# A change to a kernel

A Trainium2 kernel in raw Bass. Each change is traced through the code before it is run; then its result is given, and at the end why.

## The inputs

From the reference program:

~~~python
D_MODEL = 1024
BATCH = 1
SEQ = 256
DEPTH = 2
CHUNK = 64
N_MIXERS = 2
MLSTM_HEADS = 4
MLSTM_DK = 128
MLSTM_DV = 256
CONV_W = 4
POOL_WINDOWS = (2, 4, 8, 16)
POOL_GROUPS = 4
POOL_GW = D_MODEL // POOL_GROUPS
MEM_LEN = 256
XATTN_HEADS = 4
XATTN_HD = D_MODEL // XATTN_HEADS
D_FF = 4 * D_MODEL
N_A = (DEPTH + 1) // 2
N_B = DEPTH // 2
ALPHA = (2 * DEPTH) ** 0.25
BETA = (8 * DEPTH) ** -0.25
LN_EPS = 1e-5
DEPTH_2 = 1
N_DIFF_HEADS = 4
DIFF_HEAD_DIM = 64
DIFF_WIDTH = N_DIFF_HEADS * 2 * DIFF_HEAD_DIM
N_MLA_HEADS = 4
MLA_NOPE_DIM = 128
MLA_ROPE_DIM = 64
MLA_QK_DIM = MLA_NOPE_DIM + MLA_ROPE_DIM
MLA_V_DIM = 128
MLA_Q_RANK = 384
MLA_KV_RANK = 256
MLA_WIDTH = N_MLA_HEADS * MLA_V_DIM
MIX_WIDTH = DIFF_WIDTH + MLA_WIDTH
IN_WIDTH = 3 * DIFF_WIDTH + MLA_Q_RANK + MLA_KV_RANK + MLA_ROPE_DIM
IN_SPLITS = [DIFF_WIDTH, 2 * DIFF_WIDTH, 3 * DIFF_WIDTH,
             3 * DIFF_WIDTH + MLA_Q_RANK, 3 * DIFF_WIDTH + MLA_Q_RANK + MLA_KV_RANK]
N_MOD = 6
EPS = 1e-6
def setup_inputs(seed=0):
    out = dict(first_inputs(seed))
    for name, value in second_inputs(seed + 1).items():
        if name != "x":
            out[name + "_2"] = value
    return out
def setup_inputs(seed=0):
    import zlib
    import numpy as np
    out = dict(_drawn_inputs(seed))
    spreads = {}
    factors = {'mlstm_norm_g': 8.0,
     'pool_scale': 8.0,
     'mlp_b1': 6.071,
     'mlp_b2': 3.276,
     'lambda_q1_2': 3.104,
     'g_q_lat_2': 4.933}
    for name, (base, spread) in spreads.items():
        noise = np.random.default_rng([zlib.crc32(name.encode()), seed]).standard_normal(out[name].shape)
        drawn = base * np.exp(spread * noise) if base else spread * noise
        out[name] = __import__('jax').numpy.asarray(drawn.astype(out[name].dtype))
    for name, factor in factors.items():
        out[name] = (out[name] * factor).astype(out[name].dtype)
    return out
~~~

## The kernel

This version passes the check below. Parts that the changes do not touch are left out, as marked.

~~~python
import math
from contextlib import ExitStack
import numpy as np
import concourse.bass as bass
from concourse import mybir
F32 = mybir.dt.float32
F32R = mybir.dt.float32r
ACT = mybir.ActivationFunctionType
ALU = mybir.AluOpType
AX = mybir.AxisListType.X
ALPHA = 4 ** 0.25
LN_EPS = 1e-5
EPS = 1e-6
NEG = -1e30
NR = 4
NS = 4
CH = 2048
# ... lines 18 to 25 left out
        self.sem, self.at, self.n = sem, {}, 0
    def add(self, key):
        self.n += 1
        assert self.at.setdefault(key, self.n) == self.n, key
        return self.sem
# ... lines 31 to 36 left out
    def add(self):
        self.n += 1
        return self.sem
# ... lines 40 to 42 left out
    def then_inc(self, sem, by=1):
        return self
    def __getattr__(self, name):
        return lambda *a, **k: self
def chunk_list(I):
    out = []
    def rows(w, k0, nk, c0, c1):
        return w[k0 * 128:(k0 + nk) * 128, c0:c1].rearrange("(k p) c -> p k c", p=128)
    def add(name, src, a, b):
        out.append((name, src, a, b))
# ... lines 53 to 56 left out
        for kh in range(2):
# ... lines 58 to 61 left out
        for kh in range(2):
# ... lines 63 to 66 left out
    for i in range(2):
# ... lines 68 to 73 left out
        for j in range(18):
            if j < 16:
                add(("w1", i, j), rows(I["mlp_w1"][i], 0, 8, 256 * j, 256 * j + 256), 8, 256)
            if j > 1:
                add(("w2", i, j - 2), rows(I["mlp_w2"][i], 2 * j - 4, 2, 0, 1024), 2, 1024)
            if 2 <= j < 14:
# ... lines 80 to 89 stand in the diff
    dqk(0)
    dqk(2)
    dv(0)
    dqk(1)
    dv(1)
# ... lines 95 to 117 left out
def build_program(nc, I, out):
    ctx = ExitStack()
    with ctx:
        def sb(name, shape, dt=F32):
            return ctx.enter_context(nc.sbuf_tensor(name, shape, dt))
        def sem(name):
            return ctx.enter_context(nc.semaphore(name))
# ... lines 125 to 128 left out
        RAW = [sb(f"raw{i}", [128, CH]) for i in range(NR)]
# ... lines 130 to 133 left out
        S = sb("S", [128, 8, 256])
        XH = sb("XH", [128, 8, 256], F32R)
        XL = sb("XL", [128, 8, 256], F32R)
        KV = sb("KV", [128, 4096])
        FHT = sb("FHT", [128, 1280], F32R)
        FLT = sb("FLT", [128, 1280], F32R)
        AR = sb("AR", [128, 8800])
# ... lines 141 to 144 left out
        PC = sb("PC", [128, 278])
        SM = sb("SM", [128, 352])
        BN = sb("BN", [128, 2, 16])
        YB = [ctx.enter_context(nc.psum_tensor(f"YB{i}", [128, 512], F32)) for i in range(4)]
        WB = [ctx.enter_context(nc.psum_tensor(f"WB{i}", [128, 512], F32)) for i in range(4)]
        sm_at = {}
        def cols(key, n):
            if key not in sm_at:
                a = max((b for _, b in sm_at.values()), default=0)
                sm_at[key] = (a, a + n)
                assert a + n <= 352
            a, b = sm_at[key]
            return SM[:, a:b]
        halves = lambda w: w.rearrange("p (f c) -> p f c", f=2)
# ... lines 159 to 186 left out
        MOD = AR[:, 0:6144]
        ONE = TMP[:, 2048:2176]
        MC = cols("mc", 32)
        GB = AR[:, 6144:8192].rearrange("p (n c) -> p n c", n=2)
# ... lines 191 to 197 stand in the diff
        PTS = [Uf[:, 1536:1920], AR[:, 5504:5888]]
        OTS = [w.rearrange("p (t c) -> p t c", t=2) for w in (AR[:, 5888:6144], BV[1][:, 384:640])]
        E2 = [[Uf[:, 768 * n + 384 * m:768 * n + 384 * m + 384] for m in range(2)] for n in range(2)]
        CS = AR[:, 8192:8704].rearrange("p (n c) -> p n c", n=2)
# ... lines 202 to 208 stand in the diff
        LKH, LKL = (w[:, 768:1280].rearrange("p (k c) -> p k c", k=2) for w in (FHT, FLT))
        RT = Sf[:, 0:256].rearrange("p (t c) -> p t c", t=2)
        RA = Sf[:, 256:384].rearrange("p (n t c) -> p n t c", n=2, t=2)
# ... lines 212 to 215 left out
        JX = {"mix": [KV[:, 2048:3072], KV[:, 3072:4096]]}
        JX["ffn"] = JX["out"] = [AR[:, 0:1024], AR[:, 1024:2048]]
        SG = [AR[:, 1024 * n:1024 * n + 512] for n in range(2)]
        SU = [AR[:, 1024 * n + 512:1024 * n + 1024] for n in range(2)]
        chunks = chunk_list(I)
        mms = [n for n, c in enumerate(chunks) if c[0][0] not in ("ada", "pool")]
# ... lines 222 to 228 stand in the diff
        d_x = [sem(f"in_x{t}") for t in range(2)]
        d_bv = [sem(f"in_bv{n}") for n in range(2)]
        w_hi, w_lo, w_ada, w_pool = (count(n) for n in "w_hi w_lo w_ada w_pool".split())
        pe_turn, pe_front, pe_mlstm, pe_rows, pe_xa, pe_mlp, pe_pool, pe_mod, pe_mix, pe_ffn = (
            count("pe_" + n) for n in "turn front mlstm rows xa mlp pool mod mix ffn".split())
        act_front, act_mlstm, act_y, act_ln, act_xa, act_mlp, act_pool, act_mod, act_mix, act_ffn = (
            count("act_" + n) for n in "front mlstm y ln xa mlp pool mod mix ffn".split())
        dve_zero, dve_front, dve_mlstm, dve_y, dve_ln, dve_xa, dve_mlp, dve_mod, dve_mix, dve_ffn = (
            count("dve_" + n) for n in "zero front mlstm y ln xa mlp mod mix ffn".split())
        po_front, po_mlstm, po_ln, po_mod, po_mix = (
            count("po_" + n) for n in "front mlstm ln mod mix".split())
        act_own, dve_own, po_own = (sem(n + "_own") for n in ("act", "dve", "po"))
        def tensor(e):
            used, holder = [0], [None] * 4
            def bank(key):
                i = used[0] % 4
                used[0] += 1
                if holder[i] is not None:
                    e.wait_ge(*freed.get(holder[i], (dve_own, 1)))
                holder[i] = key
                bank_of[key] = WB[i]
                return WB[i]
            def fm(m, a, b, off, o, xh=XH, xl=XL, hi=None, lo=None):
                H, L = WH[m % NS], WL[m % NS]
                at = lambda k: slice(k * b + off, k * b + off + 128)
# ... lines 254 to 266 left out
            def tm(m, a, b, c0, c1, o, t, k0, start, stop, xh=XH, xl=XL, hi=None, lo=None, pick=None, amid=None):
                tk = slice(128 * t, 128 * t + 128)
                pick = pick or (lambda w, k: w[:, k * b + c0:k * b + c1])
                H, L = WH[m % NS], WL[m % NS]
                e.wait_ge(*w_hi[m])
                for k in range(a):
                    if hi:
                        hi(k)
                    e.matmul(o, xh[:, k0 + k, tk], pick(H, k), start=start and k == 0, stop=False)
                if amid:
                    amid()
                e.wait_ge(*w_lo[m])
                for k in range(a):
                    e.matmul(o, xh[:, k0 + k, tk], pick(L, k), start=False, stop=False)
                for k in range(a):
                    if lo:
                        lo(k)
                    f = e.matmul(o, xl[:, k0 + k, tk], pick(H, k), start=False, stop=stop and k == a - 1)
                return f
            def rows(stage, j, names, xs, first, last, free=None, amid=None):
                ms = [M[n] for n in names]
                for t in range(2):
                    order = [(nb, n) for nb in range(2) for n in range(len(ms))]
                    if t == 0:
                        order.sort(key=lambda x: x[1])
                    for i, (nb, n) in enumerate(order):
                        m, (xh, xl, k0, hi, lo) = ms[n], xs[n]
                        if free and n == 0:
                            e.wait_ge(*free(t, nb))
                        if amid and t == 1 and i == 3:
                            amid()
                        f = tm(m, 2, 1024, 512 * nb, 512 * nb + 512, YB[2 * t + nb][:, :], t, k0,
                               first and n == 0, last and n == len(ms) - 1, xh, xl,
                               hi and nb == 0 and (lambda k: hi(t, k)), lo and nb == 0 and (lambda k: lo(t, k)))
                        if last and n == len(ms) - 1:
                            f.then_inc(pe_rows.add((stage, t, nb)))
                if not last:
                    f.then_inc(pe_rows.add((stage, j)))
                for m in ms:
                    ends[m] = pe_rows[(stage, 1, 1) if last else (stage, j)]
            def pair(s, names, cnt, free):
                ms = [M[n] for n in names]
# ... lines 309 to 316 left out
                def first(n, t):
                    hi = ln_hi(s, t) if n == 0 else None
# ... lines 319 to 360 left out
            for j in range(4):
                m, W = M["in", j], bank(("in", j))
                for f in range(2):
                    p = fm(m, 8, 256, 128 * f, W[:, 256 * f:256 * f + 256],
                           hi=x_hi if j == f == 0 else None, lo=x_lo if j == f == 0 else None)
# ... lines 366 to 414 left out
            def keys(j):
                m, W = M["mk", j], bank(("mk", j))
                for f in range(2):
                    p = fm(m, 8, 256, 128 * f, W[:, 256 * f:256 * f + 256],
                           hi=mt_hi if j == f == 0 else None, lo=mt_lo if j == f == 0 else None)
# ... lines 420 to 432 left out
            def head_c(h):
# ... lines 434 to 436 left out
                for t in range(2):
                    Y = YB[(2 * h + t) % 4]
# ... lines 439 to 481 left out
            def ln_hi(s, t, k0=0):
                def wait(k):
                    k = k0 + k
                    if by_row(s):
                        if k % 4 == 0:
                            e.wait_ge(*act_ln["hi", s, t, k // 4])
                    elif k % 2 == 0:
                        e.wait_ge(*(dve_ln if on_dve(t, k // 2) else act_ln)["hi", s, t, k // 2])
                return wait
            def ln_lo(s, t, k0=0):
                n = 4 if by_row(s) else 2
                def wait(k):
                    if (k0 + k) % n == 0:
                        e.wait_ge(*dve_ln["lo", s, t, (k0 + k) // n])
                return wait
            rows("wout", 2, [("wout", 2), ("wout", 3)], [y(2), y(3)], False, True, amid=lambda: ln_turn("00", 0, 0))
            ln_turn("00", 0, 1)
            def xattn(i, s, after):
# ... lines 500 to 538 left out
                def free(t, nb):
# ... lines 540 to 562 left out
            def mlp(i, s, also=None):
# ... lines 564 to 566 left out
                def free(t, nb):
# ... lines 568 to 627 left out
            def modulation(part):
                if part == 0:
                    e.wait_ge(*w_ada[N["ada", 7, 2]])
# ... lines 631 to 635 left out
                                 start=True, stop=True)
                if part == 3:
                    p.then_inc(pe_mod.add("mc"))
# ... lines 639 to 670 stand in the diff
                if kh == 0:
                    p.then_inc(pe_mix.add(("dv", "half")))
                ends[m] = pe_mix["dv", "half" if kh == 0 else 1]
            def dqk(j):
                m, W = M["dqk", j], bank(("dqk", j))
                for f in range(2):
                    p = fm(m, 8, 256, 128 * f, W[:, 256 * f:256 * f + 256])
                p.then_inc(pe_mix.add(("dqk", j)))
                ends[m] = pe_mix["dqk", j]
            def latents(_):
                for t in range(2):
                    e.wait_ge(*dve_mix["kl", t])
                    turn(("lk", t), lambda k: KL[:, t, 128 * k:128 * k + 128], range(2), pe_turn)
                for t in range(2):
                    e.wait_ge(*dve_mix["ql", t])
                    turn(("lq", t), lambda k: QL[:, t, 128 * k:128 * k + 128], range(3), pe_turn)
            def rope_key(_):
# ... lines 688 to 691 left out
                p.then_inc(pe_mix.add("kpe"))
            def q_up(j):
                m = M["qup", j]
                for g in range(2):
                    W = bank(("qup", j, g))
                    for f in range(2):
                        new = j == g == f == 0
                        p = fm(m, 3, 512, 256 * g + 128 * f, W[:, 256 * f:256 * f + 256], LQH, LQL,
                               (lambda k: e.wait_ge(*act_mix["lq", 1])) if new else None,
                               (lambda k: e.wait_ge(*dve_mix["lq", 1])) if new else None)
                    p.then_inc(pe_mix.add(("qup", j, g)))
                ends[m] = pe_mix["qup", j, 1]
            def kv_up(_):
                m = M["kvup",]
                for g in range(2):
                    W = bank(("kup", g))
                    for f in range(2):
                        new = g == f == 0
                        p = fm(m, 2, 1024, 256 * (2 * g + f), W[:, 256 * f:256 * f + 256], LKH, LKL,
                               (lambda k: e.wait_ge(*act_mix["lk", 1])) if new else None,
                               (lambda k: e.wait_ge(*dve_mix["lk", 1])) if new else None)
                    p.then_inc(pe_mix.add(("kup", g)))
                for t in range(2):
                    W = bank(("vup", t))
                    p = tm(m, 2, 1024, 0, 0, W[:, :].rearrange("p (h c) -> p h c", h=4), t, 0, True, True, LKH, LKL,
                           pick=lambda w, k: w[:, 0:2048].rearrange(
                               "p (k h c) -> p k h c", k=2, h=4)[:, k, :, 128:256])
                    p.then_inc(pe_mix.add(("vup", t)))
                ends[m] = pe_mix["vup", 1]
            def diff_s(h):
# ... lines 722 to 732 stand in the diff
                e.wait_ge(*dve_mix[done, h])
                for b in range(3):
                    p = e.transpose(W[:, 128 * b:128 * b + 128], E2[h % 2][0][:, 128 * b:128 * b + 128], IDN[:, :])
                p.then_inc(pe_mix.add(("pt",) + key))
            def diff_t(h):
                turn_p(("d", h), h, "e")
            def diff_v(h):
                W, P = bank(("do", h)), PTS[h % 2]
                e.wait_ge(*act_mix["pt", "d", h])
                e.wait_ge(*act_mix["dv", 1])
# ... lines 743 to 745 left out
                e.matmul(W[:, 128:256], P[:, 256:384], DV[:, 1, hs], start=False, stop=True
                         ).then_inc(pe_mix.add(("do", h)))
            def diff_o(h):
                W, OT = bank(("dt", h)), OTS[h % 2]
                e.wait_ge(*dve_mix["ot", h])
                for t in range(2):
# ... lines 752 to 758 stand in the diff
                    e.wait_ge(*act_mix["kpe"])
# ... lines 760 to 766 stand in the diff
            def mla_v(h):
                W, P = bank(("mo", h)), PTS[h % 2]
                e.wait_ge(*act_mix["pt", "m", h])
                hs = slice(128 * h, 128 * h + 128)
                e.matmul(W[:, 0:128], V2[:, 0, hs], P[:, 0:128], start=True, stop=True)
                e.matmul(W[:, 128:256], V2[:, 0, hs], P[:, 128:256], start=True, stop=False)
                e.matmul(W[:, 128:256], V2[:, 1, hs], P[:, 256:384], start=False, stop=True
                         ).then_inc(pe_mix.add(("mo", h)))
            def xo(b):
                if b < 2:
                    hi = lambda t, k: e.wait_ge(*act_mix["xd", b])
                    lo = lambda t, k: e.wait_ge(*dve_mix["xd", b])
                else:
                    hi = lambda t, k: e.wait_ge(*act_mix["mo", 2 * b - 4 + k])
                    lo = lambda t, k: e.wait_ge(*dve_mix["mo", 2 * b - 4 + k])
                return XH, XL, 2 * b, hi, lo
# ... lines 783 to 796 stand in the diff
                if f in steps:
                    steps[f](int(n))
            rows("wout2", 4, [("wout2", 1), ("wout2", 3)], [xo(1), xo(3)], False, True, amid=lambda: ln_turn("ffn", 0, 0))
            ln_turn("ffn", 0, 1)
            def up(name, j):
                m, W = M[name, j], bank((name, j))
# ... lines 803 to 806 left out
            def down(js):
                def free(t, nb):
                    return dve_mix["gated", 1, nb] if t else dve_ffn["u", 0] if nb else act_ffn["g", 0]
                rows("down", js[0], [("down", n) for n in js],
                     [(halves(FH[n % 2]), halves(FL[n % 2]), 0, lambda t, k, n=n: e.wait_ge(*act_ffn["h", n]),
# ... lines 812 to 824 left out
        def scalar(e):
            at, steps_ = [0], Steps(act_own)
            def hi_to(m):
                while at[0] < len(mms) and at[0] <= m:
                    k = at[0]
                    at[0] += 1
                    n = mms[k]
                    name, _, a, b = chunks[n]
                    raw, w = RAW[n % NR], WH[k % NS]
                    e.wait_ge(*landed(n))
                    if k >= NS:
                        e.wait_ge(*ends.get(k - NS, (act_own, 1)))
                    if name[0] == "qup":
                        for o, s in qup_parts(w, raw):
                            f = e.copy(o, s)
                    else:
                        f = e.copy(w[:, 0:a * b], raw[:, 0:a * b])
                    f.then_inc(w_hi.add(k))
# ... lines 843 to 919 left out
            def head_c(h):
                for t in range(2):
                    Y, w = YB[(2 * h + t) % 4], cols(("hc", h, t), 4)
# ... lines 923 to 943 left out
            def y_blocks(q):
                for t in range(2):
                    W = bank_of.get(("y", t, q), WB[0])
                    e.wait_ge(*pe_turn["y", t, q])
                    for n in range(4):
                        k = 4 * q + n
                        f = e.activation((XH[:, k] if q else YH[:, k])[:, 128 * t:128 * t + 128],
                                         W[:, 128 * n:128 * n + 128], ACT.Identity,
                                         scale=PC[:, C_NG + k:C_NG + k + 1])
# ... lines 953 to 955 left out
            y_blocks(0)
            mem_values(1)
# ... lines 958 to 964 stand in the diff
                        if on_dve(t, q):
                            continue
                        W = bank_of.get(("ln", s, t, q), WB[0])
                        e.wait_ge(*pe_turn["ln", s, t, q])
                        for n, k in enumerate((2 * q, 2 * q + 1)):
                            f = e.activation(S[:, k, tk], W[:, 128 * n:128 * n + 128], ACT.Identity,
                                             bias=b(k), scale=g(k))
                        f.then_inc(act_ln.add(("s", s, t, q)))
                        freed["ln", s, t, q] = act_ln["s", s, t, q]
# ... lines 974 to 979 stand in the diff
                s = f"{i}{j}"
                for t in range(2):
                    for h in range(2):
                        W = bank_of.get(("ln", s, t, h), WB[0])
                        e.wait_ge(*pe_turn["ln", s, t, h])
                        e.copy(XH[:, 4 * h:4 * h + 4, 128 * t:128 * t + 128],
                               W[:, :].rearrange("p (k c) -> p k c", k=4)).then_inc(act_ln.add(("hi", s, t, h)))
                    if t == 0:
                        hi_to(m)
            def pair_out(names, cnt, i):
                for n, name in enumerate(names):
                    hi_to(M[name] + 3)
                    e.wait_ge(*{"wq": pe_xa, "w1": pe_mlp}[name[0]][("pair",) + name])
                    e.copy(CT[n], YB[n][:, :]).then_inc(cnt.add(("ct", i, n)))
# ... lines 994 to 1045 left out
            def mlp(i, R0):
                pair_out([("w1", i, 0), ("w1", i, 1)], act_mlp, i)
                for j in range(16):
# ... lines 1049 to 1067 left out
                    e.copy(FH[j % 2], RS).then_inc(act_mlp.add(("h", i, j)))
# ... lines 1069 to 1073 left out
            for t in range(2):
                tk = slice(128 * t, 128 * t + 128)
                for g in range(4):
                    e.wait_ge(*pe_pool[t, g])
                    W = bank_of.get(("pool", g), WB[0])
                    e.copy(S[:, 2 * g:2 * g + 2, tk], halves(W[:, :])[:, :, tk]).then_inc(act_pool.add((t, g)))
# ... lines 1080 to 1083 left out
            mlp(1, KV)
            def rms_half(s, t, h):
                cs = slice(512 * h, 512 * h + 512)
                e.activation(JX[s][t][:, cs], X[:, t, cs], ACT.Square, scale=1 / 32, accum_out=cols(("rms", s, t), 4)[:, h:h + 1]
                             ).then_inc(act_ln.add(("ms", s, t, h)))
# ... lines 1089 to 1110 stand in the diff
                    e.wait_ge(*act_mix["kl", t])
                e.activation(V2[:, t, 0:n], W[:, 0:n], ACT.Square, accum_out=w[:, 0:1]).then_inc(act_mix.add((name, t)))
            def dqk(j):
                hi_to(M["dqk", j] + 3)
                W = bank_of.get(("dqk", j), WB[0])
                e.wait_ge(*pe_mix["dqk", j])
# ... lines 1117 to 1124 stand in the diff
                hi_to(M["dv", kh] + 3)
                if kh == 1:
                    for t in range(2):
                        e.wait_ge(*pe_mix["dv", t])
                        e.copy(DV[:, t, :], YB[t][:, :]).then_inc(act_mix.add(("dv", t)))
            def minus_lambda(_):
                e.wait_ge(*dve_mix["lam1"])
                e.activation(LAM[:, 0:2], LAM[:, 0:2], ACT.Exp).then_inc(act_mix.add("lam"))
            def latents(_):
                for name, n, H, c in (("lk", 2, LKH, C_GK), ("lq", 3, LQH, C_GQ)):
                    for t in range(2):
                        W = bank_of.get((name, t), WB[0])
                        e.wait_ge(*pe_turn[name, t])
                        for k in range(n):
                            f = e.activation(H[:, k, 128 * t:128 * t + 128], W[:, 128 * k:128 * k + 128], ACT.Identity,
                                             scale=PC[:, c + k:c + k + 1])
                        f.then_inc(act_mix.add((name, t)))
# ... lines 1142 to 1150 stand in the diff
                W = bank_of.get(("qup", j, 0), WB[0])
                e.wait_ge(*pe_mix["qup", j, 0])
                e.copy(QN[:, 2 * j:2 * j + 2, :], halves(W[:, :])).then_inc(act_mix.add(("qn", j)))
                freed["qup", j, 0] = act_mix["qn", j]
            def kv_up(_):
                hi_to(M["kvup",] + 3)
                for g in range(2):
                    W = bank_of.get(("kup", g), WB[0])
                    e.wait_ge(*pe_mix["kup", g])
                    e.copy(KN[:, 2 * g:2 * g + 2, :], halves(W[:, :])).then_inc(act_mix.add(("kup", g)))
                    freed["kup", g] = act_mix["kup", g]
                e.wait_ge(*dve_mix["ql", 1])
                for t in range(2):
                    W = bank_of.get(("vup", t), WB[0])
                    e.wait_ge(*pe_mix["vup", t])
                    e.copy(V2[:, t, :], W[:, :]).then_inc(act_mix.add(("vup", t)))
                    freed["vup", t] = act_mix["vup", t]
            def softmax(E, w, c, key):
                e.wait_ge(*dve_mix[("max",) + key])
                e.activation(E[:, 0:128], E[:, 0:128], ACT.Exp, bias=w[:, c:c + 1], accum_out=w[:, c + 2:c + 3])
                e.activation(E[:, 128:384], E[:, 128:384], ACT.Exp, bias=w[:, c + 1:c + 2],
                             accum_out=w[:, c + 3:c + 4]).then_inc(act_mix.add(("exp",) + key))
# ... lines 1173 to 1189 left out
            def diff_v(h):
                W, w, OT = bank_of.get(("do", h), WB[0]), cols(("do", h), 4), OTS[h % 2]
                e.wait_ge(*pe_mix["do", h])
                if h > 1:
                    e.wait_ge(*pe_mix["dt", h - 2])
# ... lines 1195 to 1203 left out
            def mla_v(h):
                W = bank_of.get(("mo", h), WB[0])
                e.wait_ge(*pe_mix["mo", h])
                e.copy(XH[:, 4 + h, :], W[:, 0:256]).then_inc(act_mix.add(("mo", h)))
            def merged(b):
                e.wait_ge(*dve_mix["om", 2 * b])
                e.wait_ge(*dve_mix["om", 2 * b + 1])
                e.wait_ge(*pe_mix["dqk", 3])
# ... lines 1212 to 1221 stand in the diff
            for f, n in MIXER:
                if f in steps:
                    steps[f](int(n))
            hi_to(M["wout2", 1] + 3)
# ... lines 1226 to 1271 left out
        def vector(e):
            at, steps_ = [0, 0], Steps(dve_own)
            def step(f):
                f.then_inc(steps_.add())
                e.wait_ge(*steps_.now())
            def lo_to(m):
                while at[0] < len(chunks) and at[1] <= m:
                    n = at[0]
                    at[0] += 1
                    name, _, a, b = chunks[n]
                    raw = RAW[n % NR]
                    if name[0] == "ada":
                        _, k, c = name
# ... lines 1285 to 1415 left out
            def head_c(h):
                for t in range(2):
                    Y, w = YB[(2 * h + t) % 4], cols(("hc", h, t), 4)
# ... lines 1419 to 1475 left out
                e.tensor_copy(XH[:, 2 * q:2 * q + 2, tk], S[:, 2 * q:2 * q + 2, tk]).then_inc(dve_ln.add(("hi", s, t, q)))
            def rms_low(s, t, q):
                tk = slice(128 * t, 128 * t + 128)
                e.wait_ge(*(dve_ln if on_dve(t, q) else act_ln)["hi", s, t, q])
                e.tensor_tensor(XL[:, 2 * q:2 * q + 2, tk], S[:, 2 * q:2 * q + 2, tk],
                                XH[:, 2 * q:2 * q + 2, tk].bitcast(F32), ALU.subtract
                                ).then_inc(dve_ln.add(("lo", s, t, q)))
# ... lines 1483 to 1500 left out
            class Norm:
# ... lines 1502 to 1505 left out
                def head(self, t, h):
                    s, cs = self.s, slice(512 * h, 512 * h + 512)
                    e.wait_ge(*self.x_in(t, h))
                    e.wait_ge(*pe_rows[self.rows, t, h])
                    e.scalar_tensor_tensor(U[:, t, cs], X[:, t, cs], ALPHA, YB[2 * t + h][:, :], ALU.mult, ALU.add
                                           ).then_inc(dve_ln.add(("u", s, t, h)))
                    e.wait_ge(*dve_ln["u", s, t, h])
                    e.bn_stats(BN[:, t, 6 * h:6 * h + 6], U[:, t, cs]).then_inc(steps_.add())
                    if h == 1:
                        e.wait_ge(*steps_.now())
                        step(e.bn_aggr(BN[:, t, 12:14], BN[:, t, 0:12]))
                        e.tensor_scalar(BN[:, t, 13:14], BN[:, t, 13:14], LN_EPS, None, ALU.add
                                        ).then_inc(dve_ln.add(("var", s, t)))
                def centre(self, t, h):
                    s, cs = self.s, slice(512 * h, 512 * h + 512)
                    e.wait_ge(*self.g_in)
                    e.scalar_tensor_tensor(U[:, t, cs], U[:, t, cs], BN[:, t, 12:13], BV[self.g][:, cs],
                                           ALU.subtract, ALU.mult).then_inc(dve_ln.add(("c", s, t, h)))
                def scale(self, t, h):
                    s, cs = self.s, slice(512 * h, 512 * h + 512)
                    e.wait_ge(*self.b_in)
                    e.wait_ge(*po_ln["r", s, t])
                    e.wait_ge(*dve_ln["c", s, t, h])
                    if self.x_read:
                        e.wait_ge(*self.x_read(h))
                    e.scalar_tensor_tensor(X[:, t, cs], U[:, t, cs], BN[:, t, 14:15], BV[self.b][:, cs],
                                           ALU.mult, ALU.add).then_inc(dve_ln.add(("x", s, t, h)))
                def low(self, t, h):
                    s = self.s
                    W, at_ = bank_of.get(("ln", s, t, h), WB[0]), (slice(None), slice(4 * h, 4 * h + 4),
                                                                  slice(128 * t, 128 * t + 128))
                    e.wait_ge(*act_ln["hi", s, t, h])
                    e.tensor_tensor(XL[at_], W[:, :].rearrange("p (k c) -> p k c", k=4), XH[at_].bitcast(F32),
# ... lines 1539 to 1547 stand in the diff
                    self.centre(1, 0)
                    self.low(0, 0)
                    self.scale(1, 0)
                    self.low(0, 1)
                    self.centre(1, 1)
# ... lines 1553 to 1654 left out
            n12 = Norm(1, 2, "w21", lambda t, h: dve_mlp["b2", 1, t, h])
            def rms_z(s, t, h):
                cs = slice(512 * h, 512 * h + 512)
                e.wait_ge(*po_ln["r", s, t])
                e.tensor_scalar(U[:, t, cs], X[:, t, cs], cols(("rms", s, t), 4)[:, 3:4], None, ALU.mult
                                ).then_inc(dve_ln.add(("z", s, t, h)))
            g, b = lambda k: MC[:, 8 + k:9 + k], lambda k: MC[:, k:k + 1]
            n12.head(0, 0)
# ... lines 1663 to 1681 stand in the diff
            evac("mix", 1, 3, g, b)
            for q in range(4):
                rms_low("mix", 1, q)
            def minus_lambda(_):
# ... lines 1686 to 1691 left out
            def latent(name, t, dst, n):
                w = cols((name, t), 2)
                e.wait_ge(*po_mix[name, t])
                e.tensor_scalar(dst[:, 0:n], dst[:, 0:n], w[:, 1:2], None, ALU.mult).then_inc(dve_mix.add((name, t)))
# ... lines 1696 to 1721 left out
            def dv(kh):
# ... lines 1723 to 1747 left out
            def diff_s(h):
# ... lines 1749 to 1759 left out
                w2 = w[:, 0:8].rearrange("p (m c) -> p m c", m=2)[:, :, 2:4]
# ... lines 1761 to 1781 left out
            def mla_s(h):
                E, w = E2[h % 2][0], cols(("ms", h), 6)
                if before := e_before("e", h):
                    e.wait_ge(*pe_mix[before])
                e.wait_ge(*pe_mix["ms", h])
# ... lines 1787 to 1799 left out
            def merged(b):
                e.wait_ge(*act_mix["xd", b])
                e.tensor_tensor(XL[:, 2 * b:2 * b + 2, :], DQ[:, 2 * b:2 * b + 2, :],
# ... lines 1803 to 1812 stand in the diff
                if f in steps:
                    steps[f](int(n))
            def gated(rows, cnt, n, t, h):
                cs = slice(512 * h, 512 * h + 512)
# ... lines 1817 to 1829 left out
            def low_h(j, src):
                e.wait_ge(*act_ffn["h", j])
                e.tensor_tensor(FL[j % 2], src, FH[j % 2].bitcast(F32), ALU.subtract).then_inc(dve_ffn.add(("h", j)))
# ... lines 1833 to 1858 left out
        def gpsimd(e):
            steps_, loads, users = Steps(po_own), [0], [None, None]
            def step(f):
                f.then_inc(steps_.add())
                e.wait_ge(*steps_.now())
# ... lines 1864 to 1897 left out
            def before_mlp(i):
                n, _ = bvec(("b2", i), I["mlp_b2"][i])
# ... lines 1900 to 1917 left out
            e.wait_ge(*landed(p))
# ... lines 1919 to 1929 left out
            bvec(("g", "12"), I["ln_g"][1, 2])
            bvec(("b", "12"), I["ln_b"][1, 2])
# ... lines 1932 to 1945 stand in the diff
                    rsqrt(w[:, 1:2], w[:, 0:1], po_mix.add((name, t)))
            for h in range(4):
                w = cols(("do", h), 4)
                e.wait_ge(*act_mix["osq", h])
                step(e.tensor_scalar(w[:, 0:2], w[:, 0:2], 1 / 128, EPS, ALU.mult, ALU.add))
                rsqrt(w[:, 2:4], w[:, 0:2], po_mix.add(("do", h)))
            rms_stats("ffn")
            users[:] = [dve_ln["z", "ffn", 1, 1]] * 2
            bvec("final", I["g_final_2"])
# ... lines 1955 to 1969 stand in the diff
            w_in = I["mlstm_w_in"][0]
            e.dma_start(IDN[:, :], I["c_idn"]).then_inc(d_idn, 16)
# ... lines 1972 to 1979 left out
            for dst, src in ((ROWS[0:32, 0, :], mat(I["mlstm_conv_w"][0])), (ROWS[32:80, 0, :], lnr(I["ln_g"])),
                             (ROWS[80:128, 0, :], lnr(I["ln_b"])), (ROWS[0:64, 1, :], mat(I["mlp_b1"])),
                             (ROWS[64:72, 1, :], vec(I["mlstm_norm_g"][0])), (ROWS[72:80, 1, :], vec(I["c_2"][0])),
                             (ROWS[0:8, 2, :], vec(I["g_mix_2"][0])), (ROWS[8:16, 2, :], vec(I["g_ffn_2"][0])),
                             (ROWS[16:19, 2, :], vec(I["g_q_lat_2"][0])), (ROWS[19:21, 2, :], vec(I["g_kv_lat_2"][0])),
# ... lines 1985 to 1991 stand in the diff
                                     (BV[1][:, 256:384], I["c_rope_t"]), (AR[:, 8192:8704], I["c_rope_f"])):
                        e.dma_start(dst, src).then_inc(d_tb, 16)
                    for k, x in enumerate(("q1", "q2", "k1", "k2")):
# ... lines 1995 to 2058 left out
~~~

## The check

Each version is built for the chip and then run in the instruction-level simulator with its race detector on. The run must end, and the outputs must be finite and agree with the reference within bounds. A version can fail by a data race, a semaphore race, a deadlock, NaN or inf, wrong values, a read of memory that it has not written, or a refusal by the build. The simulator fills memory that was never written with NaN and refuses most reads of bytes that still belong to an earlier tile. The race detector takes semaphore waits and drains, with what follows from them, as order. Queue order serves between TensorE's matmuls and transposes, except in the row-tile case below; on another engine it does not order a compute instruction's write after an earlier compute instruction's read, whatever the distance. It also counts as data races, when nothing orders them, two engines on one PSUM bank and 32-partition quadrant, reads included; two matmuls from different row tiles of one tiling mode into one bank and quadrant; and two Pool instructions in which different Q7 cores both read or both write the same 16 partitions, the cores being counted from each operand's start partition. A wait on an engine's compute instruction covers its earlier compute instructions. Most reads of SBUF or PSUM bytes last written under another tensor's name are refused, padding included.

## Change 1, to the kernel above

~~~diff
--- before.py
+++ after.py
@@ -80,10 +80,9 @@
                 k, c = ada.pop(0)
                 add(("ada", k, c), I["w_ada_2"][0][k * 128:(k + 1) * 128, 2048 * c:2048 * c + 2048], 1, 2048)
     w2i = I["w_in_2"][0]
-    for kh in range(2):
-        add(("kl", kh), rows(w2i, 4 * kh, 4, 1920, 2240), 4, 320)
-    for kh in range(2):
-        add(("ql", kh), rows(w2i, 4 * kh, 4, 1536, 1920), 4, 384)
+    add(("lat", 0), rows(w2i, 0, 6, 1920, 2240), 6, 320)
+    add(("lat", 1), [rows(w2i, 6, 2, 1920, 2240), rows(w2i, 0, 3, 1536, 1920)], 1, 2 * 320 + 3 * 384)
+    add(("lat", 2), rows(w2i, 3, 5, 1536, 1920), 5, 384)
     dqk = lambda j: add(("dqk", j), rows(w2i, 0, 8, 256 * j, 256 * j + 256), 8, 256)
     qup = lambda j: add(("qup", j), rows(I["w_q_up_2"][0], 0, 3, 384 * j, 384 * j + 384), 3, 384)
     dv = lambda kh: add(("dv", kh), rows(w2i, 4 * kh, 4, 1024, 1536), 4, 512)
@@ -191,7 +190,7 @@
         Uf = U[:, :, :].rearrange("p t c -> p (t c)")
         Sf = S[:, :, :].rearrange("p k c -> p (k c)")
         DQ = AR[:, 0:1024].rearrange("p (h c) -> p h c", h=4)
-        KD = AR[:, 1024:3072].rearrange("p (h s c) -> p h s c", h=4, s=2)
+        KD = AR[:, 1024:2048].rearrange("p (h c) -> p h c", h=4)
         DV = AR[:, 3072:4096].rearrange("p (t c) -> p t c", t=2)
         QL = AR[:, 4096:4864].rearrange("p (t c) -> p t c", t=2)
         KL = AR[:, 4864:5504].rearrange("p (t c) -> p t c", t=2)
@@ -202,7 +201,7 @@
         QN = KV[:, 0:1024].rearrange("p (h c) -> p h c", h=4)
         QPE = KV[:, 1024:1536].rearrange("p (j c) -> p j c", j=2)
         KN = KV[:, 1536:2560].rearrange("p (h c) -> p h c", h=4)
-        KPE = KV[:, 2560:3072].rearrange("p (s c) -> p s c", s=2)
+        KPE = KV[:, 2560:2816]
         V2 = Sf[:, 384:1408].rearrange("p (t c) -> p t c", t=2)
         QT2 = [Sf[:, 1536:1792], Sf[:, 1792:2048]]
         LQH, LQL = (w[:, 0:768].rearrange("p (k c) -> p k c", k=3) for w in (FHT, FLT))
@@ -222,7 +221,8 @@
         N = {c[0]: n for n, c in enumerate(chunks)}
         M = {chunks[n][0]: m for m, n in enumerate(mms)}
         s_raw = [sem(f"raw_in{i}") for i in range(NR)]
-        landed = lambda n: (s_raw[n % NR], 16 * (n // NR + 1))
+        parts = lambda n: chunks[n][1] if isinstance(chunks[n][1], list) else [chunks[n][1]]
+        landed = lambda n: (s_raw[n % NR], 16 * sum(len(parts(i)) for i in range(n % NR, n + 1, NR)))
         ends, freed, bank_of, bv_of = {}, {}, {}, {}
         d_idn, d_rows, d_gates, d_tab, d_mem, d_mod, d_wm, d_tb, d_lam, d_out0, d_out1 = (
             sem("in_" + n) for n in "idn rows gates tab mem mod wm tb lam out0 out1".split())
@@ -639,32 +639,36 @@
             mlp(1, "11", modulation)
             for n in range(2):
                 for h in range(2):
-                    if n == h == 1:
+                    if n == 1 and h == 0:
                         ln_turn("mix", 0, 0)
                         ln_turn("mix", 0, 1)
                     e.wait_ge(*dve_ln["u", "12", n, h])
                     src = (2048, 5120)[n] + 512 * h
                     e.matmul(YB[2 * n + h][:, :], ONE, MOD[:, src:src + 512], start=True, stop=True
                              ).then_inc(pe_mod.add(("g", n, h)))
-            def latent(name, width, Y, t, free, amid=None):
-                e.wait_ge(*free)
-                for kh in range(2):
-                    m = M[name, kh]
-                    new = name == "kl"
-                    p = tm(m, 4, width, 0, width, Y[:, 0:width], t, 4 * kh, kh == 0, kh == 1,
-                           hi=ln_hi("mix", t, 4 * kh) if new else None, lo=ln_lo("mix", t, 4 * kh) if new else None,
-                           amid=amid if kh == 1 else None)
-                    if kh == 1:
+            def latent(name, t, amid=None):
+                width, Y, cuts = {"kl": (320, YB[t], ((0, 0, 6), (1, 0, 2))),
+                                  "ql": (384, YB[2 + t], ((1, 640, 3), (2, 0, 5)))}[name]
+                e.wait_ge(*act_mod["g", 0 if name == "kl" else 1, t])
+                k0 = 0
+                for n, (c, at, a) in enumerate(cuts):
+                    m, new = M["lat", c], name == "kl"
+                    p = tm(m, a, width, 0, 0, Y[:, 0:width], t, k0, n == 0, n == 1,
+                           hi=ln_hi("mix", t, k0) if new else None, lo=ln_lo("mix", t, k0) if new else None,
+                           pick=lambda w, k: w[:, at + k * width:at + k * width + width],
+                           amid=amid if n == 1 else None)
+                    k0 += a
+                    if n == 1:
                         p.then_inc(pe_mix.add((name, t)))
                     elif t == 1:
-                        p.then_inc(pe_mix.add((name, "half")))
+                        p.then_inc(pe_mix.add((name, "first")))
                     if t == 1:
-                        ends[m] = pe_mix[name, "half" if kh == 0 else 1]
+                        ends[m] = pe_mix[name, "first" if n == 0 else 1]
             def dv(kh):
                 m = M["dv", kh]
                 for t in range(2):
                     if kh == 0:
-                        e.wait_ge(*dve_mix["ql", t])
+                        e.wait_ge(*act_mix["kl", t])
                     p = tm(m, 4, 512, 0, 512, YB[t][:, :], t, 4 * kh, kh == 0, kh == 1)
                     if kh == 1:
                         p.then_inc(pe_mix.add(("dv", t)))
@@ -722,11 +726,11 @@
                 for m in range(2):
                     W = bank(("ds", h, m))
                     if m == 0:
-                        e.wait_ge(*po_mix["zero"])
                         e.wait_ge(*act_mix["dqk", h // 2])
                         e.wait_ge(*act_mix["dqk", 2 + h // 2])
-                    e.matmul(W[:, 0:128], DQ[:, h, 0:128], KD[:, h, m, 0:128], start=True, stop=True)
-                    e.matmul(W[:, 128:384], DQ[:, h, 128:256], KD[:, h, m, :], start=True, stop=True
+                    ps = slice(64 * m, 64 * m + 64)
+                    e.matmul(W[:, 0:128], DQ[ps, h, 0:128], KD[ps, h, 0:128], start=True, stop=True)
+                    e.matmul(W[:, 128:384], DQ[ps, h, 128:256], KD[ps, h, :], start=True, stop=True
                              ).then_inc(pe_mix.add(("ds", h, m)))
             def turn_p(key, h, done):
                 W = bank(("pt",) + key)
@@ -752,7 +756,7 @@
                     p = e.transpose(W[:, 128 * t:128 * t + 128], OT[:, t, :], IDN[:, :])
                 p.then_inc(pe_mix.add(("dt", h)))
             def mla_s(h):
-                W = bank(("ms", h))
+                W, ps = bank(("ms", h)), slice(64 * (h % 2), 64 * (h % 2) + 64)
                 if h % 2 == 0:
                     e.wait_ge(*dve_mix["qpe", h // 2])
                     e.wait_ge(*act_mix["qn", h // 2])
@@ -760,7 +764,7 @@
                     e.wait_ge(*act_mix["vup", 1])
                 for o, tq, n in ((slice(0, 128), slice(0, 128), 128), (slice(128, 384), slice(128, 256), 256)):
                     e.matmul(W[:, o], QN[:, h, tq], KN[:, h, 0:n], start=True, stop=False)
-                    p = e.matmul(W[:, o], QPE[:, h // 2, tq], KPE[:, h % 2, 0:n], start=False, stop=True)
+                    p = e.matmul(W[:, o], QPE[ps, h // 2, tq], KPE[ps, 0:n], start=False, stop=True)
                 p.then_inc(pe_mix.add(("ms", h)))
             def mla_t(h):
                 turn_p(("m", h), h, "m")
@@ -783,14 +787,14 @@
             def mixed(n):
                 j = (0, 2, 1, 3)[n]
                 rows("wout2", n, [("wout2", j)], [xo(j)], n == 0, False,
-                     (lambda t, nb: (act_mix["dv", nb] if t == 0 else act_mix["kl", nb])) if n == 0 else None)
+                     (lambda t, nb: (act_mix["dv", nb] if t == 0 else act_mix["ql", nb])) if n == 0 else None)
             def turn_mix():
                 ln_turn("mix", 1, 0)
                 ln_turn("mix", 1, 1)
-            latent("kl", 320, YB[2], 0, act_mod["g", 1, 0])
-            latent("ql", 384, YB[0], 0, act_mod["g", 0, 0], turn_mix)
-            latent("kl", 320, YB[3], 1, act_mod["g", 1, 1])
-            latent("ql", 384, YB[1], 1, act_mod["g", 0, 1])
+            latent("kl", 0)
+            latent("ql", 0, turn_mix)
+            latent("kl", 1)
+            latent("ql", 1)
             steps = {"k": dqk, "l": latents, "z": rope_key, "v": dv, "u": kv_up, "q": q_up, "a": diff_s, "b": diff_t,
                      "c": diff_v, "d": diff_o, "e": mla_s, "f": mla_t, "g": mla_v, "r": mixed}
             for f, n in MIXER:
@@ -958,7 +962,7 @@
             hi_to(M["wout", 0] + 3)
             y_blocks(1)
             hi_to(M["wout", 2] + 3)
-            def norm(s, g, b, between):
+            def norm(s, g, b, between, amid=None):
                 for t in range(2):
                     tk = slice(128 * t, 128 * t + 128)
                     for q in range(4):
@@ -974,6 +978,8 @@
                         e.wait_ge(*act_ln["s", s, t, q])
                         e.copy(XH[:, 2 * q:2 * q + 2, tk], S[:, 2 * q:2 * q + 2, tk]
                                ).then_inc(act_ln.add(("hi", s, t, q)))
+                        if t == q == 0 and amid:
+                            amid()
                     if t == 0:
                         between()
             def ln(i, j, m):
@@ -1089,22 +1095,23 @@
             def gate_rows(n, h):
                 e.wait_ge(*pe_mod["g", n, h])
                 e.copy(GB[:, n, 512 * h:512 * h + 512], YB[2 * n + h][:, :]).then_inc(act_mod.add(("g", n, h)))
-            def mix_half(t):
-                for h in range(2):
-                    e.wait_ge(*dve_ln["x", "12", t, h])
-                    rms_half("mix", t, h)
+            def mix_square(t, h):
+                e.wait_ge(*dve_ln["x", "12", t, h])
+                rms_half("mix", t, h)
             def mix_between():
+                gate_rows(1, 0)
+                mix_square(1, 0)
+                gate_rows(0, 1)
+                mix_square(1, 1)
                 gate_rows(1, 1)
-                hi_to(M["w2", 1, 15] + 4)
-                mix_half(1)
-            mix_half(0)
-            gate_rows(0, 0)
-            gate_rows(0, 1)
-            gate_rows(1, 0)
+            mix_square(0, 0)
+            mix_square(0, 1)
+            hi_to(M["lat", 2])
             e.wait_ge(*dve_mod["mc"])
-            norm("mix", lambda k: MC[:, 8 + k:9 + k], lambda k: MC[:, k:k + 1], mix_between)
+            norm("mix", lambda k: MC[:, 8 + k:9 + k], lambda k: MC[:, k:k + 1], mix_between,
+                 lambda: gate_rows(0, 0))
             def latent(name, t, dst, n):
-                W, w = YB[{"kl": 2, "ql": 0}[name] + t], cols((name, t), 2)
+                W, w = YB[{"kl": 0, "ql": 2}[name] + t], cols((name, t), 2)
                 e.wait_ge(*pe_mix[name, t])
                 e.copy(dst, W[:, 0:dst.shape[1]])
                 if name == "ql":
@@ -1117,8 +1124,7 @@
                 if j < 2:
                     f = e.copy(DQ[:, 2 * j:2 * j + 2, :], halves(W[:, :]))
                 else:
-                    e.copy(KD[0:64, 2 * j - 4:2 * j - 2, 0, :], halves(W[:, :])[0:64])
-                    f = e.copy(KD[64:128, 2 * j - 4:2 * j - 2, 1, :], halves(W[:, :])[64:128])
+                    f = e.copy(KD[:, 2 * j - 4:2 * j - 2, :], halves(W[:, :]))
                 f.then_inc(act_mix.add(("dqk", j)))
                 freed["dqk", j] = act_mix["dqk", j]
             def dv(kh):
@@ -1142,9 +1148,7 @@
             def rope_key(_):
                 W = bank_of.get("kpe", WB[0])
                 e.wait_ge(*pe_mix["kpe"])
-                e.wait_ge(*po_mix["zero"])
-                e.copy(KPE[0:64, 0, :], W[0:64, 0:256])
-                e.copy(KPE[64:128, 1, :], W[64:128, 0:256]).then_inc(act_mix.add("kpe"))
+                e.copy(KPE, W[:, 0:256]).then_inc(act_mix.add("kpe"))
                 freed["kpe"] = act_mix["kpe"]
             def q_up(j):
                 hi_to(M["qup", j] + 3)
@@ -1212,10 +1216,10 @@
                 e.copy(XH[:, 2 * b:2 * b + 2, :], DQ[:, 2 * b:2 * b + 2, :]).then_inc(act_mix.add(("xd", b)))
             def mixed(n):
                 hi_to(M["wout2", (0, 2, 1, 3)[n]] + 3)
-            for name, dst, n in (("kl", KL, 256), ("ql", QL, 384)):
-                hi_to(M[name, 1] + 3)
-                for t in range(2):
-                    latent(name, t, dst[:, t, :], n)
+            for t in range(2):
+                hi_to(M["lat", 2] + 1 + t)
+                latent("kl", t, KL[:, t, :], 256)
+                latent("ql", t, QL[:, t, :], 384)
             steps = {"k": dqk, "n": minus_lambda, "l": latents, "z": rope_key, "v": dv, "u": kv_up, "q": q_up,
                      "a": diff_s, "b": diff_t, "c": diff_v, "e": mla_s, "f": mla_t, "g": mla_v, "x": merged,
                      "r": mixed}
@@ -1539,9 +1543,10 @@
                                     ALU.subtract).then_inc(dve_ln.add(("lo", s, t, h)))
                     freed["ln", s, t, h] = dve_ln["lo", s, t, h]
                 def first(self):
-                    for h in range(2):
-                        self.centre(0, h)
-                        self.scale(0, h)
+                    self.centre(0, 0)
+                    self.centre(0, 1)
+                    self.scale(0, 0)
+                    self.scale(0, 1)
                 def second(self):
                     self.head(1, 0)
                     self.head(1, 1)
@@ -1663,19 +1668,19 @@
             n12.head(0, 1)
             n12.first()
             n12.head(1, 0)
-            n12.head(1, 1)
             rms_z("mix", 0, 0)
             rms_z("mix", 0, 1)
-            n12.centre(1, 0)
-            n12.scale(1, 0)
+            n12.head(1, 1)
             evac("mix", 0, 1, g, b)
             rms_low("mix", 0, 0)
             rms_low("mix", 0, 1)
+            n12.centre(1, 0)
+            rms_low("mix", 0, 2)
+            n12.scale(1, 0)
+            rms_low("mix", 0, 3)
             n12.centre(1, 1)
             n12.scale(1, 1)
-            rms_low("mix", 0, 2)
-            rms_low("mix", 0, 3)
-            lo_to(M["w2", 1, 15] + 4)
+            lo_to(M["lat", 2])
             rms_z("mix", 1, 0)
             rms_z("mix", 1, 1)
             evac("mix", 1, 1, g, b)
@@ -1803,10 +1808,10 @@
                                 XH[:, 2 * b:2 * b + 2, :].bitcast(F32), ALU.subtract).then_inc(dve_mix.add(("xd", b)))
             def mixed(n):
                 lo_to(M["wout2", (0, 2, 1, 3)[n]] + 3)
-            for name, dst, n in (("kl", KL, 256), ("ql", QL, 384)):
-                lo_to(M[name, 1] + 3)
-                for t in range(2):
-                    latent(name, t, dst[:, t, :], n)
+            for t in range(2):
+                lo_to(M["lat", 2] + 1 + t)
+                latent("kl", t, KL[:, t, :], 256)
+                latent("ql", t, QL[:, t, :], 384)
             steps = {"k": dqk, "n": minus_lambda, "l": latents, "y": rotary, "v": dv, "u": kv_up, "q": q_up,
                      "a": diff_s, "c": diff_v, "d": diff_o, "e": mla_s, "g": mla_v, "x": merged, "r": mixed}
             for f, n in MIXER:
@@ -1932,14 +1937,8 @@
             for t in range(2):
                 ln_stats("12", (t,))
                 rms_stats("mix", (t,))
-            e.wait_ge(*po_ln["r", "mix", 1])
-            step(e.memset(KD[64:128, :, 0, :], 0.0))
-            step(e.memset(KD[0:64, :, 1, :], 0.0))
-            step(e.memset(KPE[64:128, 0, :], 0.0))
-            e.memset(KPE[0:64, 1, :], 0.0).then_inc(po_mix.add("zero"))
-            e.wait_ge(*po_mix["zero"])
-            for name, n in (("kl", 256), ("ql", 384)):
-                for t in range(2):
+            for t in range(2):
+                for name, n in (("kl", 256), ("ql", 384)):
                     w = cols((name, t), 2)
                     e.wait_ge(*act_mix[name, t])
                     step(e.tensor_scalar(w[:, 0:1], w[:, 0:1], 1 / n, EPS, ALU.mult, ALU.add))
@@ -1955,15 +1954,18 @@
             rms_stats("out")
         def sync(e):
             def load(n):
-                _, src, a, b = chunks[n]
                 if n >= NR:
                     before = chunks[n - NR][0]
                     e.wait_ge(*(w_ada[n - NR] if before[0] == "ada" else
                                 pe_rows["pool", 1, 1] if before[0] == "pool" else w_lo[M[before]]))
-                dst = RAW[n % NR][:, 0:a * b]
-                if len(src.shape) == 3:
-                    dst = dst.rearrange("p (a b) -> p a b", a=a)
-                e.dma_start(dst, src).then_inc(s_raw[n % NR], 16)
+                c = 0
+                for src in parts(n):
+                    size = math.prod(src.shape[1:])
+                    dst = RAW[n % NR][:, c:c + size]
+                    if len(src.shape) == 3:
+                        dst = dst.rearrange("p (a b) -> p a b", a=src.shape[1])
+                    e.dma_start(dst, src).then_inc(s_raw[n % NR], 16)
+                    c += size
             vec = lambda v: v.rearrange("(k c) -> k c", c=128)
             mat = lambda v: v.rearrange("i (k c) -> (i k) c", c=128)
             lnr = lambda v: v.rearrange("i j (k c) -> (i j k) c", c=128)
@@ -1985,7 +1987,7 @@
                              (ROWS[21:22, 2, :], vec(I["g_diff_out_2"][0]))):
                 e.dma_start(dst, src).then_inc(d_rows, 16)
             for n in range(2, len(chunks)):
-                if n == N["kl", 0] + 8:
+                if n == N["dv", 1]:
                     e.wait_ge(*pe_mod["g", 1, 1])
                     e.wait_ge(*dve_ln["x", "12", 1, 1])
                     for dst, src in ((BV[0][:, :], I["c_alibi"]), (BV[1][:, 0:256], I["c_causal"]),
~~~

### Trace

1. Hunks in order.
- Chunks: four `kl`/`ql` chunks become `lat` 0..2; `lat` 1 has two DMA parts.
- `KD` shrinks to `AR[:, 1024:2048]`, `KPE` to `KV[:, 2560:2816]`; the `s` axis goes.
- `landed` counts parts on `s_raw`.
- TensorE: `ln_turn("mix", 0, ·)` moves before gate (1,0); `latent` uses `YB[t]` for kl, `YB[2+t]` for ql; `dv` waits `act_mix["kl", t]`.
- `diff_s`, `mla_s`: operands sliced to 64 partitions, `po_mix["zero"]` waits removed.
- `mixed` waits `act_mix["ql", nb]`.
- ScalarE: `amid` in `norm`, gate copies reordered, banks swapped, full-width copies into `KD` and `KPE`, loops now t-major.
- VectorE: `Norm.first` and the n12 sequence reordered, loops t-major.
- GpSimd: four memsets removed, loop t-major.
- Sync: `load` per part; table loads move to `N["dv", 1]`.

2. Chunk sizes and cuts. `lat` 0 is 6·320 = 1920, `lat` 1 is 640 + 1152 = 1792, `lat` 2 is 5·384 = 1920, each under `CH` = 2048. kl reads k = 0..5 from `lat` 0 and k = 6, 7 from `lat` 1 at offset 0. ql reads k = 0..2 from `lat` 1 at 640, ending at 1792, and k = 3..7 from `lat` 2. `load` puts part 0 at columns 0:640 and part 1 at 640:1792, and `hi_to` copies `a*b` = 1792 columns. Layout and cuts agree.

3. Can `landed` be met early? With v the slot's count before `lat` 1, both parts add 16 and the wait is v+32; no wait stands at v+16. The next load into that slot waits `w_lo[M[before]]`, so no third DMA is in flight on the semaphore. The count is exact.

4. Release of weight slots. `ends[M["lat", 1]]` is set by kl at t = 1 to `pe_mix["kl", 1]`, then overwritten by ql, n = 0, with `pe_mix["ql", "first"]`, the last reader. `hi_to(M["lat", 2])` reuses the slot of chunk `lat0`−2, which belongs to the MLP. `hi_to(M["lat", 2] + 1)` reuses that of `lat0`−1. `hi_to(M["lat", 2] + 2)` at t = 1 reuses `lat` 0 and waits `pe_mix["kl", "first"]`; TensorE reaches that after ql t = 0 and `turn_mix`, none of which needs the t = 1 latent copies. No cycle there.

5. Can the gate order deadlock? TensorE issues g(0,0), g(0,1), turns t = 0, g(1,0), g(1,1), kl0. g(1,0) into `YB[2]` waits `dve_ln["u", "12", 1, 0]` from `head(1, 0)`, which precedes `rms_z("mix", 0, ·)`. g(1,1) waits `head(1, 1)`, issued before `evac("mix", 0, 1)`. ScalarE runs `gate_rows(0, 0)` inside `norm` at t = q = 0, then (1,0), (0,1), (1,1) in `mix_between`. `mix_square(1, 0)` needs `scale(1, 0)`, which follows `rms_low("mix", 0, 2)`, whose `hi` comes from the t = 0 part of `norm`, earlier than `mix_between`. kl0 waits `act_mod["g", 0, 0]`, ql0 `["g", 1, 0]`, kl1 `["g", 0, 1]`, ql1 `["g", 1, 1]`: banks `YB[0]`, `YB[2]`, `YB[1]`, `YB[3]`, each matching the copy `YB[2 * n + h]`. Every wait has an earlier producer. The bank pairing inside `ln_turn` for "mix" is in lines left out.

6. Reuse of `YB`. `dv` writes `YB[t]` after `act_mix["kl", t]`, the Square that last reads that bank on ScalarE. `mixed(0)` writes `YB[2 + nb]` after `act_mix["ql", nb]`, the reader of the ql bank. Both waits follow the swap.

7. Removed memsets and their waits. `po_mix["zero"]` ordered ScalarE's `KPE` writes after `po_ln["r", "mix", 1]`, hence after the Squares into `JX["mix"]` = `KV[:, 2048:4096]`. `KPE` lies in that range and is written by ScalarE, as the Squares were; `rope_key` waits `pe_mix["kpe"]`, and TensorE earlier waited on `ln_hi("mix", 1, ·)`, which comes after `mix_square(1, 1)`. `KD` overlays `MOD`; the copy follows `gate_rows(1, 1)` with its wait on `pe_mod["g", 1, 1]`. The copies fill all 128 partitions of `KD` and `KPE`, so no unwritten byte is read.

8. `diff_s` row tiles. `ps` is 0:64 for m = 0 and 64:128 for m = 1. The Trainium skill, "TensorE: Matmul & The Clock Gate", states that the row of the tile position is where `lhsT` and `rhs` start in SBUF. So m = 0 is row tile 0 and m = 1 row tile 64, both K = 64. `bank(("ds", h, m))` is called once per m, giving consecutive `WB` banks; the two matmuls inside one bank share one `ps`. A later owner of the bank passes `e.wait_ge(*freed.get(holder[i], ...))`, after the reader that waited on the last matmul. The two row tiles never share an unguarded bank.

9. `mla_s` by hand. Does one bank receive two row tiles of one mode? h = 0, bank W: matmul 1 K = 128 to `W[:, 0:128]`, start; matmul 2 K = 64, partitions 0:64, accumulating; matmul 3 K = 128 to `W[:, 128:384]`; matmul 4 K = 64, partitions 0:64. h = 1 takes another bank with `ps` = 64:128; h = 2 uses 0:64, h = 3 uses 64:128. Within a bank both K = 64 matmuls have the same row tile, and the K = 128 ones are the full array, a different tiling mode. The Trainium skill, "PSUM — Partial Sum Buffer", gives the collision for two writes from different row tiles of one tiling mode; the check words its rule the same way. For a full-array matmul next to a 64-row one the Trainium skill does not say. By the check's printed specific rule, odd h, row 0 of size 128 against row 64 of size 64 on the same bytes, is no race.

10. Accumulation and values. Matmul 3's start clears the bank's bits after group 1 is complete, and matmul 4 adds onto columns 128:384 that matmul 3 set. Before, the zero half of `KPE[:, h % 2]` removed the other head's 64 rows; now the slice drops them. The old copies took `W[0:64]` and `W[64:128]` to the same partitions, so `KPE[ps]` holds the same data; likewise `KD[ps]`. Both operands start at the same partition, 0 or 64.

11. Table loads. The order after `lat` 2 is dqk0, dqk2, dv0, dqk1, dv1, so `N["dv", 1]` = `lat2`+5; the old point `kl0`+8 was dv1 too. The waits on `pe_mod["g", 1, 1]` and `dve_ln["x", "12", 1, 1]` need no chunk from dv1 on.

12. Vector and GpSimd order. `centre` and `scale` keep their waits (`dve_ln["c", ...]`, `po_ln["r", ...]`). All three engines take kl0, ql0, kl1, ql1, so the `act_mix`, `po_mix`, `dve_mix` chains agree. ScalarE's ql Square into `V2[:, t]` keeps its wait on `act_mix["kl", t]`.

13. Weighing. No fault follows from the printed lines. The riskiest new access is the K = 64 matmul `QPE[ps, h // 2, tq]` accumulating onto the K = 128 result for odd h; `W, ps = bank(("ms", h)), slice(...)` keeps one 64-row tile per bank, which closes it under the same-mode rule. A race reported there, or from the reordered "mix" sequence in lines left out, remains the main risk. The forecast is a pass.

Verdict before the run: it passes the check (chance of passing: 60 in 100).

### Result

The version failed with a data race.

~~~text
RaceCondition: Single-core race (core 0)
WRITE(S) without proper synchronization with prior op READ(S) which is DVE instruction #497, but this WRITE is only synchronized with DVE instructions through #490.
Prior Instruction I-3000 : DVE TensorTensor wait:S[act_ln]>=28 out=[dt.float32r@XL_set+128:[[2048, 128], [256, 2], [1, 128]]] in=[dt.float32@S_set+128:[[2048, 128], [256, 2], [1, 128]], dt.float32@XH_set+128:[[2048, 128], [256, 2], [1, 128]]] op=AluOpType.subtract  update:S[dve_ln]++1
Current Instruction I-1537 : ACT Activation out=[dt.float32@S_set+384:[[2048, 128], [1, 256]], dt.float32@SM_set+160:[[352, 128], [1, 1]]] in=[dt.float32@YB0_set:[[512, 128], [1, 256]], 0, 1, 0] func=ActivationFunctionType.Square  update:S[act_mix]++1
~~~

## Trying a fix

ScalarE instruction I-1537 is the kl Square of `latent` at t = 0: it reads `YB0` and writes `V2[:, 0, 0:256]`, which is `Sf[:, 384:640]`. DVE #497 (I-3000) is `rms_low("mix", 1, 0)`, reading `S[:, 0:2, 128:256]`; both touch 384:512. The write is ordered behind DVE only through #490. `pe_mix["kl", 0]` needs only the t = 0 lows. Formerly `hi_to(M["kl", 1] + 3)` waited on kl's "half" at t = 1, behind the lows of q = 0 and 1. The t-major loop with `hi_to(M["lat", 2] + 1 + t)` lost that. ql at t = 0 reaches column 768, hence q = 0 and 1 as well. A repair that leaves the Squares' output in `V2` has to order both Squares after `dve_ln["lo", "mix", 1, 1]`. A wait before the Square keeps the new order; t = 1 is already behind all lows.

~~~diff
--- before.py
+++ after.py
@@ -1115,4 +1115,5 @@
                 e.wait_ge(*pe_mix[name, t])
                 e.copy(dst, W[:, 0:dst.shape[1]])
+                e.wait_ge(*dve_ln["lo", "mix", 1, 1])
                 if name == "ql":
                     e.wait_ge(*act_mix["kl", t])
~~~

The low of q = 1 follows that of q = 0 on VectorE, and each low follows its `hi` copy, so every reader of columns 384:768 is covered. No cycle appears: VectorE reaches these lows before its own `latent` calls, needing only `norm` and `turn_mix`, neither of which needs the t = 0 Square. No count or space changes. What remains is a fault hidden behind this one, chiefly the 64-row matmuls of `mla_s` for odd h beside full-row ones in one bank. Chance of passing: 72 in 100.

The patched version passed the check.

The run confirms that ordering ScalarE behind `dve_ln["lo", "mix", 1, 1]` ends the race, and the check finds no second fault; the patched version was not run on a chip. It cures the fault. That a repair "has to order both Squares" after the low of q = 1 is too strict: kl at t = 0 writes only columns 384:640, so the low of q = 0 would do for it. At t = 1 the wait adds nothing. Beyond what is needed, the patch keeps the kl Square at t = 0, and the ql copy behind it, from running beside the low of q = 1. "needing only `norm` and `turn_mix`" is false: the lows also follow `lo_to(M["lat", 2])`. That call does not need the t = 0 Square either, so there is still no cycle.

## Why change 1 failed

The check's rule decides: a write after another engine's read needs order through a semaphore wait and what follows from it. Of the "mix" lows, `pe_mix["kl", 0]` carries only those of `ln_lo("mix", 0, ·)`. Before the change, the wait for a slot's refill supplied the order behind the t = 1 lows of q = 0 and 1.

The Trainium skill, "Trainium Architecture — The Big Picture", says engines synchronise only through semaphores. On a chip an early Square could therefore corrupt `XL[:, 1, 128:256]`, depending on timing (not run).

The trace in hindsight. Step 12 touched the line and left it: "ScalarE's ql Square into `V2[:, t]` keeps its wait on `act_mix["kl", t]`". That wait orders only Square against Square. The step never resolved `Sf[:, 384:1408]` to `S`, which `rms_low("mix", 1, q)` reads.

Step 4 held the other half: "`hi_to(M["lat", 2] + 1)` reuses that of `lat0`−1". It asked about the last reader of a slot and about cycles, not about order lost. Comparing with the old `hi_to(M[name, 1] + 3)` would have shown it. All of these lines are printed.

Step 13's "No fault follows from the printed lines" is false.

The counts in steps 2 and 11 hold. The K = 64 matmuls of step 9 stand in the patched version, which passed; that settles nothing about the chip.

To carry over. When a change regroups weight chunks or alters the argument of a prefetch call such as `hi_to`, list the slot-release waits that the call made before and after. Then check every following write on that engine, throwaway activation outputs included, against the readers of the buffer it overlays.
